# A change to a kernel

A Trainium2 kernel in raw Bass. Each change is traced through the code before it is run; then its result is given, and at the end why.

## The inputs

From the reference program:

~~~python
D_MODEL = 1024
BATCH = 1
SEQ = 1024
DEPTH = 1
DEC_BATCH = 1
DEC_SEQ = 32
PAST_LEN = 256
CHUNK = 64
Q_BLOCK = 128
SB_HEADS = 8
SB_HEAD_DIM = 64
DIFF_HEADS = 4
DIFF_HEAD_DIM = 64
SB_WIDTH = SB_HEADS * SB_HEAD_DIM
DIFF_WIDTH = DIFF_HEADS * 2 * DIFF_HEAD_DIM
MIX_WIDTH = SB_WIDTH + DIFF_WIDTH
IN_WIDTH = 3 * SB_WIDTH + 3 * DIFF_WIDTH
D_FF = 2816
RMS_EPS = 1e-6
LAMBDA_STD = 0.1
kernel_name = 'hymba_stickbreak_diffattn_macaron_step'
_drawn_inputs = setup_inputs
def setup_inputs(seed: int = 0) -> dict:
    key = jax.random.key(seed)
    ks = iter(jax.random.split(key, 40))
    f32 = jnp.float32
    def nrm(shape, scale=1.0):
        return jax.random.normal(next(ks), shape, f32) * scale
    def gain(shape):
        return 1.0 + 0.05 * nrm(shape)
    L = DEPTH
    sb_c = (L, DEC_BATCH, PAST_LEN, SB_HEADS, SB_HEAD_DIM)
    d_c = (L, DEC_BATCH, PAST_LEN, DIFF_HEADS, 2 * DIFF_HEAD_DIM)
    return {
        'x_prompt': nrm((BATCH, SEQ, D_MODEL)),
        'x_sample': nrm((DEC_BATCH, DEC_SEQ, D_MODEL)),
        'cache_sb_k': nrm(sb_c),
        'cache_sb_v': nrm(sb_c),
        'cache_diff_k': nrm(d_c),
        'cache_diff_v': nrm(d_c),
        'ff1_pre_g': gain((L, D_MODEL)),
        'ff1_w_gate': nrm((L, D_MODEL, D_FF), D_MODEL ** -0.5),
        'ff1_w_up': nrm((L, D_MODEL, D_FF), D_MODEL ** -0.5),
        'ff1_w_down': nrm((L, D_FF, D_MODEL), D_FF ** -0.5),
        'ff1_post_g': gain((L, D_MODEL)),
        'mix_pre_g': gain((L, D_MODEL)),
        'w_in': nrm((L, D_MODEL, IN_WIDTH), D_MODEL ** -0.5),
        'lam_q1': nrm((L, DIFF_HEAD_DIM), LAMBDA_STD),
        'lam_k1': nrm((L, DIFF_HEAD_DIM), LAMBDA_STD),
        'lam_q2': nrm((L, DIFF_HEAD_DIM), LAMBDA_STD),
        'lam_k2': nrm((L, DIFF_HEAD_DIM), LAMBDA_STD),
        'subln_g': gain((L, 2 * DIFF_HEAD_DIM)),
        'w_out': nrm((L, MIX_WIDTH, D_MODEL), MIX_WIDTH ** -0.5),
        'mix_post_g': gain((L, D_MODEL)),
        'ff2_pre_g': gain((L, D_MODEL)),
        'ff2_w_gate': nrm((L, D_MODEL, D_FF), D_MODEL ** -0.5),
        'ff2_w_up': nrm((L, D_MODEL, D_FF), D_MODEL ** -0.5),
        'ff2_w_down': nrm((L, D_FF, D_MODEL), D_FF ** -0.5),
        'ff2_post_g': gain((L, D_MODEL)),
        'final_g': gain((L, D_MODEL)),
    }
def setup_inputs(seed=0):
    import zlib
    import numpy as np
    out = dict(_drawn_inputs(seed))
    spreads = {}
    factors = {'lam_k1': 2.672, 'ff2_post_g': 3.592}
    for name, (base, spread) in spreads.items():
        noise = np.random.default_rng([zlib.crc32(name.encode()), seed]).standard_normal(out[name].shape)
        drawn = base * np.exp(spread * noise) if base else spread * noise
        out[name] = __import__('jax').numpy.asarray(drawn.astype(out[name].dtype))
    for name, factor in factors.items():
        out[name] = (out[name] * factor).astype(out[name].dtype)
    return out
~~~

## The kernel

This version passes the check below. Parts that the changes do not touch are left out, as marked.

~~~python
import math
from contextlib import ExitStack
import numpy as np
import concourse.bass as bass
from concourse import mybir
P = 128
D_MODEL, SEQ, DEC_SEQ, PAST = 1024, 1024, 32, 256
D_FF = 2816
HEADS_SB, HEADS_DIFF, HD = 8, 4, 64
EPS = 1e-6
LAM_INIT = 0.8 - 0.6 * math.exp(-0.3 * 0)
T = SEQ + DEC_SEQ
NT, TT = 3, T // 3
KC = D_MODEL // P
FF_ITERS = D_FF // P // 2
FF_PIECES = 6
SB_UNITS = HEADS_SB * HD // P
DIFF_UNITS = HEADS_DIFF
UNITS = SB_UNITS + DIFF_UNITS
RING = 3
TP = SEQ + P
KCOLS = TP + PAST
KBLK = KCOLS // P
VW = 192
# ... lines 25 to 28 left out
PIECE_IN = PIECE_FF1 + FF_PIECES * FF_ITERS
# ... lines 30 to 32 left out
G_FF1_PRE, G_FF1_POST, G_MIX_PRE, G_MIX_POST, G_FF2_PRE, G_FF2_POST, G_FINAL = range(7)
# ... lines 34 to 75 left out
NQK, NV, NVT = 5, 4, 3
Q_PROMPT, K_PROMPT, Q_SAMPLE, K_SAMPLE, K_CACHE = range(NQK)
V_LOW, V_HIGH, V_SAMPLE, V_CACHE = range(NV)
# ... lines 79 to 85 stand in the diff
SUB_TILES = NT * (DIFF_UNITS - 1)
POST_DVE = 4
def v_pair(t, b, n):
    return t.rearrange("p (b x d) -> p b x d", x=3, d=HD)[:, b:b + n, 0:3:2, :]
def v_one(t, b, n):
# ... lines 91 to 93 left out
def v_in(layout, src, n):
    return src.rearrange("p (b x d) -> p b x d", x=2, d=HD) if layout is v_pair else src
def build(nc, xT, wg1, wu1, wd1, w_mix, wg2, wu2, wd2, k_cache, v_cache, gains_d, lam_d, consts_d, dist_d,
          yT_out, kv_out):
    ctx = ExitStack()
    with ctx:
        where = [1152]
        def at(name, shape, dt, offset=None):
            size = 4 * int(np.prod(shape[1:]))
            if offset is None:
                offset = where[0]
                where[0] += -(-size // 32) * 32
            return nc.alloc_sbuf_tensor_at(name, shape, dt, offset=offset)
        xh = at("xh", [P, KC, T], F32R)
        xl = at("xl", [P, KC, T], F32R)
        roots, squares = (at(n, [P, DIFF_UNITS, T], F32, 1152 + 4 * T * (SB_UNITS + c)) for n, c in (("roots", 0), ("squares", KC)))
        y_at = where[0]
# ... lines 111 to 119 left out
        gains = at("gains", [P, 7 * KC + 1], F32)
        lamv = at("lamv", [HD, 4], F32)
        lamp = at("lamp", [HD, 2], F32)
        lame = at("lame", [P, 2], F32)
        neglam = at("neglam", [P, 1], F32)
# ... lines 125 to 129 left out
        ident, ones, m01, mneg = cst[:, 0, :], cst[:, 1, :], cst[:, 4, :], cst[:, 5, :]
        shared = where[0]
        resid = at("resid", [P, KC, T], F32)
        rstd = at("rstd", [P, T], F32)
        sq = at("sq", [P, 2, T], F32)
        tmp = at("tmp", [P, 2, T], F32)
        hh = at("hh", [P, 2, T], F32R)
        hl = at("hl", [P, 2, T], F32R)
        where[0] = shared
        kh = at("kh", [P, KCOLS], F32R)
        kl = at("kl", [P, KCOLS], F32R)
# ... lines 141 to 149 stand in the diff
        sph = at("sph", [P, 2, 512], F32R)
        spl = at("spl", [P, 2, 512], F32R)
        wth = at("wth", [P, 2, 512], F32R)
# ... lines 153 to 162 left out
        where[0] = temps
# ... lines 164 to 168 left out
        psA = ctx.enter_context(nc.psum_tensor("psA", [P, 3, 512], F32))
        psB = ctx.enter_context(nc.psum_tensor("psB", [P, 3, 512], F32))
        psC = ctx.enter_context(nc.psum_tensor("psC", [P, 2, 512], F32))
        Z = [psA[:, 2, :], psB[:, 0, :]]
        S = [psB[:, 1, :], psB[:, 2, :]]
# ... lines 174 to 176 left out
        DS = [psB[:, 0:2, :], psC[:, 0:2, :]]
        DT, DO = psA[:, 2, :], psB[:, 2, :]
        DVT = psB[:, 1, 0:P]
        def sem(name):
            return ctx.enter_context(nc.semaphore(name))
# ... lines 182 to 188 stand in the diff
            sem("setup_v"), sem("lam_prod"), sem("lam_sum"), sem("lam_exp"), sem("lam_half"))
        zeroed, y_zero = sem("zeroed"), sem("y_zero")
        sq_ready, sums, ln_done, rstd_ready = sem("sq_ready"), sem("sums"), sem("ln_done"), sem("rstd_ready")
        t_ready, xh_ready, x_ready, r_ready = sem("t_ready"), sem("xh_ready"), sem("x_ready"), sem("r_ready")
        out_sq, out_sum, out_sums, scaled_v, scaled_p = (
            sem("out_sq"), sem("out_sum"), sem("out_sums"), sem("scaled_v"), sem("scaled_p"))
# ... lines 195 to 202 stand in the diff
            sem("arg_whole"),
            sem("sp_ready"), sem("sph_ready"), sem("spl_ready"))
        s_full, arg_ready, carried, wt_ready, wth_ready, wtl_ready, av_done, o_full, o_done = (
            sem("s_full"), sem("arg_ready"), sem("carried"), sem("wt_ready"), sem("wth_ready"), sem("wtl_ready"),
            sem("av_done"), sem("o_full"), sem("o_done"))
        dist_ready, ds_full, ds_read, nm_ready, de_done, rl_ready, c2_ready, e2_ready, dw_ready = (
            sem("dist_ready"), sem("ds_full"), sem("ds_read"), sem("nm_ready"), sem("de_done"), sem("rl_ready"),
            sem("c2_ready"), sem("e2_ready"), sem("dw_ready"))
        dt_full, dwh_ready, dwl_ready, dav_done, do_done = (
            sem("dt_full"), sem("dwh_ready"), sem("dwl_ready"), sem("dav_done"), sem("do_done"))
        sub_sq, sub_sum, sub_ln, sub_rstd, sub_t = (
            sem("sub_sq"), sem("sub_sum"), sem("sub_ln"), sem("sub_rstd"), sem("sub_t"))
        early_full, early_out, wo_full, wo_out = (
# ... lines 216 to 226 stand in the diff
            return roots[:, e, :]
        def sub_bank(m):
            return psA[:, m % 2, 0:TT] if m < SUB_TILES else (psC[:, 0, 0:TT], psC[:, 1, 0:TT], psA[:, 2, 0:TT])[m - SUB_TILES]
        def tile(t):
            return slice(t * TT, (t + 1) * TT)
# ... lines 232 to 235 left out
        class Piece:
            def __init__(self, n, i=0, per=0):
                self.slot = n % RING
                self.landed = 16 * (n // RING + 1) + (16 * (per // RING)) * i
                self.count = n + 1 + per * i
        @block.sync
        def _(sp):
# ... lines 243 to 252 left out
            def one(w, n):
                return w[bass.ds(n, 1), :, :].rearrange("o p c -> (o p) c")
            sp.dma_start(cst[:].rearrange("p a b -> p (a b)"), consts_d).then_inc(const_in, 16)
            sp.dma_start(gains[:], gains_d).then_inc(const_in, 16)
            sp.dma_start(lamv[:], lam_d).then_inc(lam_in, 16)
            for j, (w, n) in enumerate(ff_sources(wg1, wu1, wd1, 0)):
                load_piece(w[n, :, :], Piece(PIECE_FF1 + j), j)
                if j == 0:
                    for k in range(KC):
                        sp.dma_start(resid[:, k, :], xT[k, :, :]).then_inc(x_in[k], 16)
# ... lines 263 to 265 left out
            for j in range(3):
                load_piece(w_mix[j, :, :], Piece(PIECE_IN + j))
            for k in range(KC):
                sp.wait_ge(r_ready, k + 1)
                sp.dma_start(resid_dram[k, :, :], resid[:, k, :]).then_inc(spilled, 16)
# ... lines 271 to 299 stand in the diff
            for j in range(6, KC):
                load_piece(w_mix[3 * UNITS + j, :, :], Piece(PIECE_OUT + j))
            with sp.Fori(0, FF_ITERS) as i:
                for j, (w, n) in enumerate(ff_sources(wg2, wu2, wd2, i)):
                    load_piece(one(w, n), Piece(PIECE_FF2 + j, i, FF_PIECES))
            for k in range(KC):
                sp.wait_ge(t_ready, T_FINAL + k + 1)
                sp.dma_start(yT_out[k, :, :], y[:, k, :]).then_inc(y_stored, 16)
            sp.wait_ge(y_stored, 16 * KC)
            sp.wait_ge(kv_stored, 32 * UNITS)
        def split3(pe, out, wa, wb, xa, xb, start, stop, group=True):
            pe.matmul(out, wa, xa, start=start, stop=False, skip_group_check=not group)
            pe.matmul(out, wa, xb, start=False, stop=False, skip_group_check=not group)
# ... lines 313 to 323 stand in the diff
                                             start=(k == 0 and wa is wh and ra is rh),
                                             stop=(k == KC - 1 and wa is wl))
                return last
# ... lines 327 to 330 left out
            def stats(norm):
                for k in range(KC):
                    pe.wait_ge(sq_ready, KC * (norm // 2) + k + 1)
                    ones_product(k % 2, k == 0, k == KC - 1).then_inc(sums, 1)
            def out_stats(norm):
                n = norm // 2
                pe.wait_ge(out_sum, (KC - 2) * (n + 1))
# ... lines 338 to 344 stand in the diff
                    for out, c in ((psC[:, 0, :], slice(0, 512)), (psC[:, 1, :], slice(512, SEQ)), (spare, slice(SEQ, T))):
                        last = pe.matmul(out, ones, sq[:, k % 2, c], start=k == 0, stop=k == KC - 1)
                    last.then_inc(sums, 1)
                    pe.wait_ge(x_ready, x_base + k + 1)
                    for n, (wa, ra) in enumerate(((wh, xh), (wh, xl), (wl, xh))):
                        for t in range(NT):
                            last = pe.matmul(psA[:, t, 0:TT], wa[:, piece.slot, k, :], ra[:, k, tile(t)],
                                             start=(k, n) == (0, 0), stop=(k, n) == (KC - 1, 2))
                return last
            def ffn(base, i, n_it, norm=None, x_base=None):
                ii = i + n_it
                piece = [Piece(base + j, i, FF_PIECES) for j in range(FF_PIECES)]
                for j in range(2):
                    if j == 0:
                        pe.wait_ge(y_done, 8 * ii + 7)
# ... lines 360 to 367 stand in the diff
                        pe.wait_ge(y_done, 8 * ii + 8)
                    else:
                        pe.wait_ge(h_done, 6 * ii + 3)
                    dense(psB, piece[2 * j + 1], xh, xl).then_inc(fullB, 1)
                for d in range(KC):
                    ps, full = ((psA, fullA), (psB, fullB))[d % 2]
# ... lines 374 to 390 left out
            def proj_part(unit, f, part, parts):
                piece = Piece(PIECE_IN + f // 3, unit, 3)
                bank = psA[:, f % 2, 0:TT]
                if part == 0:
# ... lines 395 to 403 stand in the diff
                    last = pe.matmul(bank, wa[:, piece.slot, k, :], xa[:, k, (f % 3) * TT:(f % 3 + 1) * TT],
                                     start=(k, n) == todo[0], stop=(k, n) == todo[-1])
                if part == parts - 1:
                    last.then_inc(proj_full, 1)
            def sub_sums(e, tiles=range(NT)):
                pe.wait_ge(sub_sq, e + 1)
                for t in tiles:
# ... lines 411 to 413 left out
                    pe.matmul(sub_bank(m), ones, sub_squares(e)[:, tile(t)], start=True, stop=True).then_inc(sub_sum, 1)
# ... lines 415 to 444 left out
            def sb_unit(unit, mode):
                def scores(unit, n):
# ... lines 447 to 455 left out
                    kc = slice(s["kb"] * P, (s["kb"] + 1) * P)
# ... lines 457 to 514 left out
            def diff_unit(unit, head, filler):
                def scores(t):
# ... lines 517 to 520 left out
                    for m in range(2):
# ... lines 522 to 524 left out
                        for c in range(0, t["nk"], 512):
                            w = min(512, t["nk"] - c)
                            qc, kc = slice(t["q0"], t["q0"] + P), slice(t["k0"] + c, t["k0"] + c + w)
# ... lines 528 to 562 left out
                for tick in range(NTILE + 1):
# ... lines 564 to 580 left out
                    if t and len(t["groups"]) > 1:
                        values(t, 1, gn)
# ... lines 583 to 597 stand in the diff
            sb_unit(0, FIRST)
            with pe.Fori(1, SB_UNITS) as i:
                sb_unit(i, MIDDLE)
            sb_unit(SB_UNITS, TAIL)
            pe.drain().then_inc(unit_done, 1)
# ... lines 603 to 616 left out
            for n, d in enumerate(OUT_ORDER):
                ps = (psA, psB)[n % 2]
# ... lines 619 to 639 left out
        def _(act):
            def split_hi(piece):
                act.wait_ge(raw_in[piece.slot], piece.landed)
                act.activation(wh[:, piece.slot, :, :], raw[:, piece.slot, :, :], ACT.Copy).then_inc(w_hi, 1)
            def root(norm):
                act.activation(tiles3(rstd[:]), bank3(psA), ACT.Ln, scale=1.0 / D_MODEL, bias=EPS).then_inc(ln_done, 1)
                act.wait_ge(ln_done, norm + 1)
                act.activation(rstd[:], rstd[:], ACT.Exp, scale=-0.5).then_inc(rstd_ready, 1)
            def square(norm, k):
                if norm > 0 or k >= 2:
                    act.wait_ge(sums, KC * (norm // 2) + k - 1)
                act.activation(sq[:, k % 2, :], resid[:, k, :], ACT.Square).then_inc(sq_ready, 1)
            def stats(norm, r_base):
                for k in range(KC):
                    act.wait_ge(r_ready, r_base + k + 1)
# ... lines 655 to 672 stand in the diff
                act.activation(sq[:, min(k, 1), :], y[:, k if chunk is None else chunk, :], ACT.Square).then_inc(out_sq, 1)
            def out_root(norm):
                act.wait_ge(out_sums, norm // 2 + 1)
                root(norm)
            def ffn_norm(norm):
                act.preload_act_table_set("natural_log_exp_and_others")
# ... lines 679 to 688 stand in the diff
                def silu(j):
                    for t in range(NT):
                        act.wait_ge(gate_done, 6 * ii + 3 * j + t + 1)
                        act.activation(tmp[:, j, tile(t)], tmp[:, j, tile(t)], ACT.Silu).then_inc(silu_done, 1)
                def hidden_hi(j):
                    for t in range(NT):
                        c = slice(t * TT, (t + 1) * TT)
                        act.wait_ge(h_done, 6 * ii + 3 * j + t + 1)
                        act.activation(hh[:, j, c], tmp[:, j, c], ACT.Copy).then_inc(hh_done, 1)
# ... lines 698 to 706 left out
                if not last and late:
                    act.wait_ge(fullB, 6 * ii + 6)
# ... lines 709 to 721 stand in the diff
            ffn(PIECE_FF1, FF_ITERS - 1, 0, late=False)
            ffn_norm(1)
# ... lines 724 to 738 stand in the diff
                    last = act.activation(qh[:, 0:SEQ], qkv[:, 0, 0:SEQ], ACT.Copy)
                elif part == K_PROMPT:
                    act.wait_ge(proj_out, 9 * unit + 6)
                    last = act.activation(kh[:, 0:SEQ], qkv[:, 1, 0:SEQ], ACT.Copy)
                elif part == Q_SAMPLE and pair:
                    for h in range(2):
                        last = act.activation(sample_q(qsh, h), qkv[HD * h:HD * h + HD, 0, SEQ:T], ACT.Copy)
                elif part == Q_SAMPLE:
                    last = act.activation(qh[:, SEQ:TP], qkv[:, 0, SEQ:TP], ACT.Copy)
# ... lines 748 to 763 stand in the diff
                elif f == 2:
                    act.wait_ge(qk_lo, NQK * unit + Q_SAMPLE + 1)
                elif f == 3:
                    act.wait_ge(kv_stored, 32 * unit + 32)
                elif f == 5:
                    act.wait_ge(qk_lo, NQK * unit + K_SAMPLE + 1)
                elif f == 6:
                    act.wait_ge(vt_full, NVT * unit + NVT)
# ... lines 772 to 845 left out
            def diff_unit(unit, head, filler):
# ... lines 847 to 859 left out
                for tick in range(NTILE + 1):
# ... lines 861 to 879 left out
                    if tick == 0:
                        split_hi(Piece(PIECE_IN + 5, unit, 3))
# ... lines 882 to 889 stand in the diff
                            split_hi(Piece(PIECE_IN + 3 + tick // 3 - 1, unit + 1, 3))
                    if not filler:
                        if tick == 0:
                            act.wait_ge(do_done, NTILE * (DIFF_UNITS - 1))
# ... lines 894 to 919 left out
            act.wait_ge(do_done, NTILE * DIFF_UNITS)
# ... lines 921 to 925 left out
            act.wait_ge(kv_stored, 32 * UNITS)
# ... lines 927 to 929 left out
                act.wait_ge(wo_out, n + 1)
                out_square(3, n, d)
# ... lines 932 to 939 stand in the diff
            ffn_norm(5)
            out_root(5)
            stats(6, 2 * KC)
        @block.vector
        def _(dve):
            dve.sem_inc(y_done, 8)
            def split_lo(piece):
# ... lines 947 to 967 stand in the diff
                if k >= 2:
                    dve.wait_ge(out_sum, (KC - 2) * n + k - 1)
                dve.tensor_tensor(sq[:, 0, :], sq[:, 0, :], sq[:, 1, :], ALU.add).then_inc(out_sum, 1)
            def input_lo(g, x_base, k):
                dve.wait_ge(xh_ready, x_base + k + 1)
                dve.scalar_tensor_tensor(xl[:, k, :], resid[:, k, :], gains[:, KC * g + k:KC * g + k + 1],
                                         xh[:, k, :].bitcast(F32), ALU.mult, ALU.subtract).then_inc(x_ready, 1)
            def post(norm, g, low=None):
                n = norm // 2
                dve.wait_ge(rstd_ready, norm + 1)
                def add(k):
                    if k < POST_DVE:
                        dve.wait_ge(scaled_v, POST_DVE * n + k + 1)
                    else:
                        dve.wait_ge(scaled_p, (KC - POST_DVE) * n + k - POST_DVE + 1)
                    dve.scalar_tensor_tensor(resid[:, k, :], y[:, k, :], gains[:, KC * g + k:KC * g + k + 1],
                                             resid[:, k, :], ALU.mult, ALU.add).then_inc(r_ready, 1)
                for k in range(KC):
                    if k < POST_DVE:
                        dve.tensor_tensor(y[:, k, :], y[:, k, :], rstd[:], ALU.mult).then_inc(scaled_v, 1)
                    if k >= 1:
                        add(k - 1)
                    if k >= 2 and low:
                        low(k - 2)
                add(KC - 1)
                if low:
                    low(KC - 2)
                    low(KC - 1)
            def ffn(base, i, n_it, last=False, norm=None):
# ... lines 997 to 1021 left out
                for d in range(KC):
                    ps, full = ((psA, fullA), (psB, fullB))[d % 2]
# ... lines 1024 to 1027 left out
                    dve.tensor_tensor(tiles3(y[:, d, :]), bank3(ps), tiles3(y[:, d, :]), ALU.add).then_inc(y_done, 1)
                    if norm is not None and d >= 2:
                        square_sum(norm, d - 1)
# ... lines 1031 to 1036 stand in the diff
                dve.tensor_scalar(gains[:, KC * g:KC * g + KC], gains[:, KC * g:KC * g + KC], 0.5, None, ALU.mult).then_inc(setup_v, 1)
            dve.tensor_scalar(gains[:, G_SUBLN:G_SUBLN + 1], gains[:, G_SUBLN:G_SUBLN + 1], 1.0 - LAM_INIT, None,
                              ALU.mult).then_inc(setup_v, 1)
            dve.wait_ge(setup_v, 4)
            split_lo(Piece(0))
            for k in range(KC):
# ... lines 1043 to 1060 stand in the diff
                    return dve.tensor_tensor(o, src, hi.bitcast(F32), ALU.subtract)
                if part == Q_PROMPT:
                    last = low(ql[:, 0:SEQ], qkv[:, 0, 0:SEQ], qh[:, 0:SEQ])
                elif part == K_PROMPT:
                    last = low(kl[:, 0:SEQ], qkv[:, 1, 0:SEQ], kh[:, 0:SEQ])
                elif part == Q_SAMPLE and pair:
                    for h in range(2):
                        last = low(sample_q(qsl, h), qkv[HD * h:HD * h + HD, 0, SEQ:T], sample_q(qsh, h))
                elif part == Q_SAMPLE:
                    last = low(ql[:, SEQ:TP], qkv[:, 0, SEQ:TP], qh[:, SEQ:TP])
# ... lines 1071 to 1082 stand in the diff
                    s = STEPS[n]
                    if not s["diag"]:
                        first.then_inc(ready, 1)
# ... lines 1086 to 1105 left out
                    masked(unit, n, dve.tensor_tensor(zs_of(n), zs_of(n), S[s["bank"]][:, s["off"]:s["off"] + s["w"]],
                                                      ALU.subtract), zs_of(n), mneg, ALU.min, arg_whole, arg_ready)
# ... lines 1108 to 1151 left out
            def diff_unit(unit, head, filler):
# ... lines 1153 to 1166 left out
                def turned_lo(t, g, gn):
                    w = P * len(t["groups"][g])
                    dve.wait_ge(dwh_ready, NGRP * head + gn + 1)
                    dve.tensor_tensor(dwl[:, gn % 2, 0:w], DT[:, 0:w], dwh[:, gn % 2, 0:w].bitcast(F32),
                                      ALU.subtract).then_inc(dwl_ready, 1)
                def weights(t):
# ... lines 1173 to 1176 left out
                    dve.tensor_tensor(c2[:, s, :], rl[:, s, 1:2], neglam[:], ALU.mult).then_inc(c2_ready, 1)
                    dve.wait_ge(c2_ready, NTILE * head + i + 1)
                    dve.tensor_scalar(maps[:, s, 1, 0:t["nk"]], maps[:, s, 1, 0:t["nk"]], c2[:, s, :], None,
                                      ALU.mult).then_inc(e2_ready, 1)
                    dve.wait_ge(e2_ready, NTILE * head + i + 1)
                    dve.scalar_tensor_tensor(maps[:, s, 0, 0:t["nk"]], maps[:, s, 0, 0:t["nk"]], rl[:, s, 0:1],
                                             maps[:, s, 1, 0:t["nk"]], ALU.mult, ALU.add).then_inc(dw_ready, 1)
# ... lines 1184 to 1190 stand in the diff
                gn = 0
                for tick in range(NTILE + 2):
# ... lines 1193 to 1209 left out
                        weights(TILES[tick])
                    if tick == 0:
# ... lines 1212 to 1219 stand in the diff
                        if 2 <= tick <= DIFF_UNITS:
                            out_lo(SB_UNITS + tick - 2)
            dve.wait_ge(lam_half, 1)
# ... lines 1223 to 1229 left out
            dve.wait_ge(dist_in, 16)
# ... lines 1231 to 1258 left out
        def _(pool):
            pool.memset(y[:], 0.0).then_inc(y_zero, 1)
            def post(norm):
                pool.wait_ge(rstd_ready, norm + 1)
                for k in range(POST_DVE, KC):
                    pool.tensor_tensor(y[:, k, :], y[:, k, :], rstd[:], ALU.mult).then_inc(scaled_p, 1)
            def scale_silu(i, n_it):
                for m in range(2 * NT):
                    c = tmp[:, m // NT, tile(m % NT)]
                    pool.wait_ge(silu_done, 6 * (i + n_it) + m + 1)
                    pool.tensor_tensor(c, c, rstd[:, tile(m % NT)], ALU.mult).then_inc(scaled_silu, 1)
            pool.wait_ge(rstd_ready, 1)
            with pool.Fori(0, FF_ITERS) as i:
                scale_silu(i, 0)
# ... lines 1273 to 1278 stand in the diff
                pool.memset(gap, 0.0).then_inc(zeroed, 1)
# ... lines 1280 to 1285 stand in the diff
                pool.tensor_tensor(wl[:, piece.slot, :, :], raw[:, piece.slot, :, :], wh[:, piece.slot, :, :].bitcast(F32),
                                   ALU.subtract).then_inc(w_ready, 1)
            def qk_low(unit, part):
                pool.wait_ge(qk_hi, NQK * unit + part + 1)
                lo, hi = ((ql, qh), (kl, kh))[part]
                pool.tensor_tensor(lo[:, 0:SEQ], qkv[:, part, 0:SEQ], hi[:, 0:SEQ].bitcast(F32), ALU.subtract).then_inc(qk_lo, 1)
            def sb_unit(unit):
                for n in range(NSTEP):
# ... lines 1294 to 1315 stand in the diff
                d = SB_UNITS + e
                pool.tensor_tensor(sub_squares(e), y[:, d, :], y[:, d, :], ALU.mult).then_inc(sub_sq, 1)
            split_lo(Piece(PIECE_IN + 5, UNITS - 1, 3))
            for d in range(SB_UNITS):
                pool.wait_ge(xh_ready, 2 * KC + d + 1)
                pool.tensor_tensor(xl[:, d, :], y[:, d, :], xh[:, d, :].bitcast(F32), ALU.subtract).then_inc(x_ready, 1)
            post(3)
            pool.wait_ge(r_ready, 2 * KC)
            pool.memset(y[:], 0.0).then_inc(y_zero, 1)
            pool.wait_ge(rstd_ready, 5)
# ... lines 1326 to 1331 left out
    before = k < q
# ... lines 1333 to 1341 left out
def kernel(**inputs):
# ... lines 1343 to 1354 left out
    kc = np.concatenate([a["cache_sb_k"][0, 0].reshape(PAST, -1), a["cache_diff_k"][0, 0].reshape(PAST, -1)], axis=1)
# ... lines 1356 to 1390 left out
~~~

## The check

Each version is built for the chip and then run in the instruction-level simulator with its race detector on. The run must end, and the outputs must be finite and agree with the reference within bounds. A version can fail by a data race, a semaphore race, a deadlock, NaN or inf, wrong values, a read of memory that it has not written, or a refusal by the build. The simulator fills memory that was never written with NaN and refuses most reads of bytes that still belong to an earlier tile.

## Change 1, to the kernel above

~~~diff
--- before.py
+++ after.py
@@ -79,7 +79,7 @@
 TILES = diff_tiles()
 NTILE = len(TILES)
 NGRP = sum(len(t["groups"]) for t in TILES)
-T_SPLIT_MIX, T_SUB, T_FINAL = 0, KC, KC + DIFF_UNITS
+T_SUB, T_FINAL = 0, DIFF_UNITS
 EARLY = 2
 EARLY_TICK = 5
 OUT_ORDER = [0, EARLY, 1] + list(range(EARLY + 1, KC))
@@ -141,9 +141,11 @@
         qh = at("qh", [P, TP], F32R)
         ql = at("ql", [P, TP], F32R)
         vh = at("vh", [P, KBLK * VW], F32R)
+        v_raw = at("v_raw", [P, KBLK * VW], F32, where[0])
         vl = at("vl", [P, KBLK * VW], F32R)
         qkv = at("qkv", [P, 3, TP], F32)
-        kvc = at("kvc", [P, 2, PAST], F32, y_at + 4 * (KC - 1) * T)
+        kc = at("kc", [P, PAST], F32)
+        mix_rstd = at("mix_rstd", [P, T], F32, y_at + 4 * (KC - 1) * T)
         temps = where[0]
         zs = at("zs", [P, ZS, 512], F32)
         u = at("u", [P, US, 512], F32)
@@ -182,7 +184,7 @@
         const_in, lam_in = sem("const_in"), sem("lam_in")
         x_in = [sem(f"x_in{k}") for k in range(KC)]
         raw_in = [sem(f"raw_in{s}") for s in range(RING)]
-        cache_in, dist_in, resid_in = sem("cache_in"), sem("dist_in"), sem("resid_in")
+        cache_in, cache_v_in, dist_in, resid_in = sem("cache_in"), sem("cache_v_in"), sem("dist_in"), sem("resid_in")
         spilled, kv_stored, y_stored = sem("spilled"), sem("kv_stored"), sem("y_stored")
         w_hi, w_ready = sem("w_hi"), sem("w_ready")
         setup_v, lam_prod, lam_sum, lam_exp, lam_half = (
@@ -195,8 +197,8 @@
         sample_ln, gate_done, scaled_silu = sem("sample_ln"), sem("gate_done"), sem("scaled_silu")
         fullA, fullB, silu_done, h_done, hh_done, hl_done, y_done = (
             sem("fullA"), sem("fullB"), sem("silu_done"), sem("h_done"), sem("hh_done"), sem("hl_done"), sem("y_done"))
-        proj_full, proj_out, vt_full, unit_done = (
-            sem("proj_full"), sem("proj_out"), sem("vt_full"), sem("unit_done"))
+        proj_full, proj_raw, proj_out, vt_full, unit_done = (
+            sem("proj_full"), sem("proj_raw"), sem("proj_out"), sem("vt_full"), sem("unit_done"))
         qk_hi, qk_lo, v_hi, v_lo = sem("qk_hi"), sem("qk_lo"), sem("v_hi"), sem("v_lo")
         z_full, zs_ready, u_ready, e_ready, l_ready, sp_whole, arg_whole, sp_ready, sph_ready, spl_ready = (
             sem("z_full"), sem("zs_ready"), sem("u_ready"), sem("e_ready"), sem("l_ready"), sem("sp_whole"),
@@ -216,11 +218,11 @@
             sem("early_full"), sem("early_out"), sem("wo_full"), sem("wo_out"))
         held = sem("held")
         block = ctx.enter_context(nc.Block())
-        def v_part(part, bank):
+        def v_part(part, v_out, bank):
             if part == V_CACHE:
-                return SEQ // P + 1, 2, kvc[:, 1, :]
+                return SEQ // P + 1, 2, v_out(v_raw, SEQ // P + 1, 2)
             n = 1 if part == V_SAMPLE else 4
-            return 4 * part, n, bank[:, 0:n * P]
+            return 4 * part, n, v_in(v_out, bank[:, 0:n * P], n)
         def sub_squares(e):
             return squares[:, e, :]
         def sub_rstd_of(e):
@@ -271,29 +273,31 @@
             for j in range(3, 6):
                 load_piece(w_mix[j, :, :], Piece(PIECE_IN + j))
             sp.wait_ge(spilled, 16 * KC)
-            def load_cache(unit):
-                sp.dma_start(kvc[:, 0, :], k_cache[bass.ds(unit, 1), :, :].rearrange("o p c -> (o p) c")).then_inc(cache_in, 16)
-                sp.dma_start(kvc[:, 1, :], v_cache[bass.ds(unit, 1), :, :].rearrange("o p c -> (o p) c")).then_inc(cache_in, 16)
-            def unit_dmas(unit, last=False):
+            def load_keys(unit):
+                sp.dma_start(kc[:], one(k_cache, unit)).then_inc(cache_in, 16)
+            def unit_dmas(unit, v_out, last=False):
                 for j in range(2):
                     load_piece(one(w_mix, 3 * unit + 6 + j), Piece(PIECE_IN + 6 + j, unit, 3))
                 sp.wait_ge(proj_out, 9 * unit + 9)
                 for j in range(2):
                     sp.dma_start(kv_out[bass.ds(2 * unit + j, 1), :, :].rearrange("o p c -> (o p) c"),
                                  qkv[:, 1 + j, 0:T]).then_inc(kv_stored, 16)
+                sp.wait_ge(v_hi, NV * unit + V_SAMPLE + 1)
+                for b in range(PAST // P):
+                    sp.dma_start(v_out(v_raw, SEQ // P + 1 + b, 1),
+                                 v_in(v_out, one(v_cache, unit)[:, b * P:(b + 1) * P], 1)).then_inc(cache_v_in, 16)
                 load_piece(one(w_mix, 3 * unit + 8), Piece(PIECE_IN + 8, unit, 3))
                 if not last:
                     sp.wait_ge(qk_lo, NQK * unit + K_CACHE + 1)
-                    sp.wait_ge(v_lo, NV * unit + V_CACHE + 1)
-                    load_cache(unit + 1)
-            load_cache(0)
+                    load_keys(unit + 1)
+            load_keys(0)
             with sp.Fori(0, SB_UNITS) as i:
-                unit_dmas(i)
+                unit_dmas(i, v_pair)
             sp.wait_ge(unit_done, 1)
             sp.dma_start(dist[:], dist_d).then_inc(dist_in, 16)
             with sp.Fori(SB_UNITS, UNITS - 1) as i:
-                unit_dmas(i)
-            unit_dmas(UNITS - 1, last=True)
+                unit_dmas(i, v_one)
+            unit_dmas(UNITS - 1, v_one, last=True)
             sp.wait_ge(unit_done, 1 + DIFF_UNITS)
             for k in range(KC):
                 sp.dma_start(resid[:, k, :], resid_dram[k, :, :]).then_inc(resid_in, 16)
@@ -313,11 +317,9 @@
             return pe.matmul(out, wb, xa, start=False, stop=stop, skip_group_check=not group)
         @block.tensor
         def _(pe):
-            def dense(ps, piece, rh, rl_, x_base=None):
+            def dense(ps, piece, rh, rl_):
                 pe.wait_ge(w_ready, piece.count)
                 for k in range(KC):
-                    if x_base is not None:
-                        pe.wait_ge(x_ready, x_base + k + 1)
                     for wa, ra in ((wh, rh), (wh, rl_), (wl, rh)):
                         for t in range(NT):
                             last = pe.matmul(ps[:, t, 0:TT], wa[:, piece.slot, k, :], ra[:, k, t * TT:(t + 1) * TT],
@@ -338,7 +340,7 @@
                 ones_product(0, True, False)
                 pe.wait_ge(out_sq, KC * (n + 1))
                 ones_product(1, False, True).then_inc(out_sums, 1)
-            def first_gate(piece, norm, x_base):
+            def first_product(piece, norm, x_base):
                 pe.wait_ge(w_ready, piece.count)
                 for k in range(KC):
                     pe.wait_ge(sq_ready, KC * (norm // 2) + k + 1)
@@ -360,8 +362,8 @@
                     else:
                         pe.wait_ge(gate_done, 6 * ii + 3)
                     if j == 0 and norm is not None:
-                        first_gate(piece[0], norm, x_base).then_inc(fullA, 1)
-                        pe.wait_ge(sample_ln, norm // 4 + 1)
+                        first_product(piece[0], norm, x_base).then_inc(fullA, 1)
+                        pe.wait_ge(sample_ln, norm // 2 + 1)
                     else:
                         dense(psA, piece[2 * j], xh, xl).then_inc(fullA, 1)
                     if j == 0:
@@ -395,9 +397,9 @@
                     if f % 3 == 0:
                         pe.wait_ge(w_ready, piece.count)
                     if f >= 2:
-                        pe.wait_ge(proj_out, 9 * unit + f - 1)
+                        pe.wait_ge(proj_raw, 9 * unit + f - 1)
                     elif f == 0 and not (isinstance(unit, int) and unit == 0):
-                        pe.wait_ge(proj_out, 9 * unit)
+                        pe.wait_ge(proj_raw, 9 * unit)
                 todo = [(k, n) for k in range(KC) for n in range(3)]
                 for k, n in todo[part * len(todo) // parts:(part + 1) * len(todo) // parts]:
                     wa, xa = ((wh, xh), (wh, xl), (wl, xh))[n]
@@ -583,15 +585,15 @@
                         gn += 1
                 pe.drain().then_inc(unit_done, 1)
             pe.wait_ge(const_in, 32)
+            pe.wait_ge(lam_prod, 1)
+            pe.matmul(psC[:, 0, 0:2], ones[0:HD, :], lamp[:], start=True, stop=True).then_inc(lam_sum, 1)
             ffn(PIECE_FF1, 0, 0, 0, 0)
             with pe.Fori(1, FF_ITERS) as i:
                 ffn(PIECE_FF1, i, 0)
             pe.wait_ge(y_done, 8 * FF_ITERS + 7)
             out_stats(1)
-            pe.wait_ge(lam_prod, 1)
-            pe.matmul(psC[:, 0, 0:2], ones[0:HD, :], lamp[:], start=True, stop=True).then_inc(lam_sum, 1)
-            stats(2)
-            dense(psA, Piece(PIECE_IN), xh, xl, KC).then_inc(proj_full, 3)
+            first_product(Piece(PIECE_IN), 2, KC).then_inc(proj_full, 3)
+            pe.wait_ge(sample_ln, 2)
             dense(psB, Piece(PIECE_IN + 1), xh, xl).then_inc(proj_full, 3)
             for f in range(6, 9):
                 proj_part(0, f, 0, 1)
@@ -655,18 +657,17 @@
                     square(norm, k)
                 act.wait_ge(sums, KC * (norm // 2 + 1))
                 root(norm)
-            def ffn_input(norm, g, k):
+            def input_hi(norm, g, k):
                 square(norm, k)
                 act.activation(xh[:, k, :], resid[:, k, :], ACT.Copy,
                                scale=gains[:, KC * g + k:KC * g + k + 1]).then_inc(xh_ready, 1)
-            def ffn_root(norm):
+            def input_root(norm, rstd=rstd):
                 act.wait_ge(sums, KC * (norm // 2 + 1))
                 act.activation(rstd[:, SEQ:T], spare, ACT.Ln, scale=1.0 / D_MODEL, bias=EPS).then_inc(sample_ln, 1)
                 act.activation(rstd[:, 0:SEQ], psC[:].rearrange("p a b -> p (a b)"), ACT.Ln, scale=1.0 / D_MODEL,
                                bias=EPS).then_inc(ln_done, 1)
                 act.wait_ge(ln_done, norm + 1)
                 act.activation(rstd[:], rstd[:], ACT.Exp, scale=-0.5).then_inc(rstd_ready, 1)
-                act.preload_act_table_set("silu_and_others")
             def out_square(norm, k, chunk=None):
                 if k >= 2:
                     act.wait_ge(out_sum, (KC - 2) * (norm // 2) + k - 1)
@@ -679,10 +680,6 @@
                 for k in range(KC):
                     act.wait_ge(y_done, 8 * (norm // 4 + 1) * FF_ITERS + k + 1)
                     out_square(norm, k)
-            def x_hi(t_base):
-                for k in range(KC):
-                    act.wait_ge(t_ready, t_base + k + 1)
-                    act.activation(xh[:, k, :], tmp[:, k % 2, :], ACT.Copy).then_inc(xh_ready, 1)
             def ffn(base, i, n_it, last=False, late=True):
                 ii = i + n_it
                 piece = [Piece(base + j, i, FF_PIECES) for j in range(2 * FF_PIECES)]
@@ -709,13 +706,16 @@
                     split_hi(piece[7])
                     split_hi(piece[8])
             act.preload_act_table_set("natural_log_exp_and_others")
+            act.wait_ge(lam_sum, 1)
+            act.activation(lame[:], psC[:, 0, 0:2], ACT.Exp).then_inc(lam_exp, 1)
             split_hi(Piece(0))
             act.wait_ge(const_in, 32)
             for k in range(KC):
                 act.wait_ge(x_in[k], 16)
-                ffn_input(0, G_FF1_PRE, k)
+                input_hi(0, G_FF1_PRE, k)
             split_hi(Piece(1))
-            ffn_root(0)
+            input_root(0)
+            act.preload_act_table_set("silu_and_others")
             split_hi(Piece(2))
             with act.Fori(0, FF_ITERS - 1) as i:
                 ffn(PIECE_FF1, i, 0)
@@ -724,15 +724,15 @@
             split_hi(Piece(PIECE_IN + 1))
             out_root(1)
             split_hi(Piece(PIECE_IN + 2))
-            stats(2, 0)
-            act.wait_ge(lam_sum, 1)
-            act.activation(lame[:], psC[:, 0, 0:2], ACT.Exp).then_inc(lam_exp, 1)
-            x_hi(T_SPLIT_MIX)
+            for k in range(KC):
+                act.wait_ge(r_ready, k + 1)
+                input_hi(2, G_MIX_PRE, k)
+            input_root(2, mix_rstd)
             def proj_evac(unit, f, bank=None):
                 act.wait_ge(proj_full, 9 * unit + f + 1)
                 bank = psA[:, f % 2, 0:TT] if bank is None else bank
                 act.activation(qkv[:, f // 3, (f % 3) * TT:(f % 3 + 1) * TT], bank, ACT.Copy,
-                               scale=HD ** -0.5 if f < 3 else 1.0).then_inc(proj_out, 1)
+                               scale=HD ** -0.5 if f < 3 else 1.0).then_inc(proj_raw, 1)
             def qk_high(unit, part, pair=True):
                 if part == Q_PROMPT:
                     act.wait_ge(proj_out, 9 * unit + 3)
@@ -748,16 +748,16 @@
                 elif part == K_SAMPLE:
                     last = act.activation(kh[:, SEQ:TP], qkv[:, 1, SEQ:TP], ACT.Copy)
                 else:
-                    act.wait_ge(cache_in, 32 * unit + 32)
-                    last = act.activation(kh[:, TP:KCOLS], kvc[:, 0, :], ACT.Copy)
+                    act.wait_ge(cache_in, 16 * unit + 16)
+                    last = act.activation(kh[:, TP:KCOLS], kc[:], ACT.Copy)
                 last.then_inc(qk_hi, 1)
             def v_high(unit, part, v_out, bank=None):
                 if part == V_CACHE:
-                    act.wait_ge(cache_in, 32 * unit + 32)
+                    act.wait_ge(cache_v_in, 32 * unit + 32)
                 else:
                     act.wait_ge(vt_full, NVT * unit + part + 1)
-                b, n, src = v_part(part, bank)
-                act.activation(v_out(vh, b, n), v_in(v_out, src, n), ACT.Copy).then_inc(v_hi, 1)
+                b, n, src = v_part(part, v_out, bank)
+                act.activation(v_out(vh, b, n), src, ACT.Copy).then_inc(v_hi, 1)
             def next_evac(unit, f):
                 if f == 0:
                     act.wait_ge(qk_lo, NQK * unit + K_PROMPT + 1)
@@ -882,8 +882,9 @@
                         qk_high(unit, Q_SAMPLE, pair=False)
                     elif tick == 1:
                         qk_high(unit, K_SAMPLE)
+                        qk_high(unit, K_CACHE)
+                    elif tick == 3:
                         v_high(unit, V_CACHE, v_one)
-                        qk_high(unit, K_CACHE)
                     if filler and 0 < tick < NTILE:
                         next_evac(unit, tick - 1)
                         if tick % 3 == 0:
@@ -932,8 +933,9 @@
             out_root(3)
             for k in range(KC):
                 act.wait_ge(r_ready, KC + k + 1)
-                ffn_input(4, G_FF2_PRE, k)
-            ffn_root(4)
+                input_hi(4, G_FF2_PRE, k)
+            input_root(4)
+            act.preload_act_table_set("silu_and_others")
             with act.Fori(0, FF_ITERS - 1) as i:
                 ffn(PIECE_FF2, i, FF_ITERS)
             ffn(PIECE_FF2, FF_ITERS - 1, FF_ITERS, last=True)
@@ -947,21 +949,6 @@
                 dve.wait_ge(w_hi, piece.count)
                 dve.tensor_tensor(wl[:, piece.slot, :, :], raw[:, piece.slot, :, :], wh[:, piece.slot, :, :].bitcast(F32),
                                   ALU.subtract).then_inc(w_ready, 1)
-            def x_split(norm, g, x_base):
-                dve.wait_ge(rstd_ready, norm + 1)
-                def scaled(k):
-                    if k >= 2:
-                        dve.wait_ge(x_ready, x_base + k - 1)
-                    dve.scalar_tensor_tensor(tmp[:, k % 2, :], resid[:, k, :], gains[:, KC * g + k:KC * g + k + 1],
-                                             rstd[:], ALU.mult, ALU.mult).then_inc(t_ready, 1)
-                def low(k):
-                    dve.wait_ge(xh_ready, x_base + k + 1)
-                    dve.tensor_tensor(xl[:, k, :], tmp[:, k % 2, :], xh[:, k, :].bitcast(F32), ALU.subtract).then_inc(x_ready, 1)
-                for k in range(KC):
-                    scaled(k)
-                    if k >= 1:
-                        low(k - 1)
-                low(KC - 1)
             def square_sum(norm, k):
                 n = norm // 2
                 dve.wait_ge(out_sq, KC * n + k + 1)
@@ -1031,6 +1018,10 @@
                 if norm is None:
                     split_lo(piece[7])
                     split_lo(piece[8])
+            dve.wait_ge(lam_in, 16)
+            dve.tensor_tensor(lamp[:], lamv[:, 0:2], lamv[:, 2:4], ALU.mult).then_inc(lam_prod, 1)
+            dve.wait_ge(lam_exp, 1)
+            dve.scalar_tensor_tensor(neglam[:], lame[:, 1:2], LAM_INIT, lame[:, 0:1], ALU.subtract, ALU.subtract).then_inc(lam_half, 1)
             dve.wait_ge(const_in, 32)
             dve.tensor_copy(tri[:], cst[:, 2:4, :]).then_inc(setup_v, 1)
             for g in (G_FF1_POST, G_FF2_POST):
@@ -1043,18 +1034,13 @@
                 input_lo(G_FF1_PRE, 0, k)
             split_lo(Piece(1))
             split_lo(Piece(2))
-            dve.wait_ge(lam_in, 16)
-            dve.tensor_tensor(lamp[:], lamv[:, 0:2], lamv[:, 2:4], ALU.mult).then_inc(lam_prod, 1)
             dve.wait_ge(rstd_ready, 1)
             with dve.Fori(0, FF_ITERS - 1) as i:
                 ffn(PIECE_FF1, i, 0)
             ffn(PIECE_FF1, FF_ITERS - 1, 0, norm=1)
             split_lo(Piece(PIECE_IN + 1))
-            post(1, G_FF1_POST)
+            post(1, G_FF1_POST, lambda k: input_lo(G_MIX_PRE, KC, k))
             split_lo(Piece(PIECE_IN + 2))
-            x_split(2, G_MIX_PRE, KC)
-            dve.wait_ge(lam_exp, 1)
-            dve.scalar_tensor_tensor(neglam[:], lame[:, 1:2], LAM_INIT, lame[:, 0:1], ALU.subtract, ALU.subtract).then_inc(lam_half, 1)
             def qk_low(unit, part, pair=True):
                 dve.wait_ge(qk_hi, NQK * unit + part + 1)
                 def low(o, src, hi):
@@ -1071,12 +1057,12 @@
                 elif part == K_SAMPLE:
                     last = low(kl[:, SEQ:TP], qkv[:, 1, SEQ:TP], kh[:, SEQ:TP])
                 else:
-                    last = low(kl[:, TP:KCOLS], kvc[:, 0, :], kh[:, TP:KCOLS])
+                    last = low(kl[:, TP:KCOLS], kc[:], kh[:, TP:KCOLS])
                 last.then_inc(qk_lo, 1)
             def v_low(unit, part, v_out, bank=None):
                 dve.wait_ge(v_hi, NV * unit + part + 1)
-                b, n, src = v_part(part, bank)
-                dve.tensor_tensor(v_out(vl, b, n), v_in(v_out, src, n), v_out(vh, b, n).bitcast(F32),
+                b, n, src = v_part(part, v_out, bank)
+                dve.tensor_tensor(v_out(vl, b, n), src, v_out(vh, b, n).bitcast(F32),
                                   ALU.subtract).then_inc(v_lo, 1)
             def sb_unit(unit, mode):
                 def masked(unit, n, first, out, table, op, whole, ready):
@@ -1184,7 +1170,7 @@
                 def output(t, gn):
                     dve.wait_ge(dav_done, NGRP * head + gn)
                     if t["i"] == 0 and not filler:
-                        dve.wait_ge(qk_lo, NQK * unit + K_CACHE + 1)
+                        dve.wait_ge(proj_out, 9 * UNITS)
                     dve.tensor_copy(y[:, bass.ds(unit, 1), t["q0"]:t["q0"] + t["nq"]],
                                     DO[:, (t["i"] % 2) * P:(t["i"] % 2) * P + t["nq"]].rearrange("p (o c) -> p o c", o=1)
                                     ).then_inc(do_done, 1)
@@ -1212,8 +1198,9 @@
                         qk_low(unit, Q_SAMPLE, pair=False)
                     elif tick == 1:
                         qk_low(unit, K_SAMPLE)
+                        qk_low(unit, K_CACHE)
+                    elif tick == 3:
                         v_low(unit, V_CACHE, v_one)
-                        qk_low(unit, K_CACHE)
                     if not filler:
                         if 1 <= tick < DIFF_UNITS:
                             sub_scale(tick - 1)
@@ -1273,6 +1260,7 @@
             post(1)
             pool.wait_ge(spilled, 16 * KC)
             pool.wait_ge(x_ready, 2 * KC)
+            pool.wait_ge(rstd_ready, 3)
             pool.memset(qkv[:, :, T:TP], 0.0).then_inc(zeroed, 1)
             for v in (vh, vl):
                 gap = v[:, :].bitcast(F32).rearrange("p (b x d) -> p b x d", x=3, d=HD)[:, :, 1, :]
@@ -1280,6 +1268,10 @@
             pool.wait_ge(setup_v, 4)
             for q in (qsh, qsl):
                 pool.memset(q[:].bitcast(F32), 0.0).then_inc(zeroed, 1)
+            def scale_proj(unit, f):
+                pool.wait_ge(proj_raw, 9 * unit + f + 1)
+                o = qkv[:, f // 3, tile(f % 3)]
+                pool.tensor_tensor(o, o, mix_rstd[:, tile(f % 3)], ALU.mult).then_inc(proj_out, 1)
             def split_lo(piece):
                 pool.wait_ge(w_ready, piece.count - 1)
                 pool.wait_ge(w_hi, piece.count)
@@ -1294,22 +1286,32 @@
                     pool.wait_ge(zs_ready, NSTEP * unit + n + 1)
                     pool.sem_inc(held, 1)
                     pool.tensor_scalar(u_of(n), zs_of(n), U_CLAMP, -3.0e38, ALU.min, ALU.max).then_inc(u_ready, 1)
+                    if n == 0:
+                        scale_proj(unit, 8)
+                    elif n > 3 and n % 3 == 1:
+                        scale_proj(unit + 1, n // 3 - 1)
                     if n == 2:
                         split_lo(Piece(PIECE_IN + 5, unit, 3))
-                    elif n > 9 and n % 9 == 1:
+                    elif n > 9 and n % 9 == 2:
                         split_lo(Piece(PIECE_IN + 3 + n // 9 - 1, unit + 1, 3))
                     elif n == NBIG:
                         qk_low(unit + 1, Q_PROMPT)
                     elif n == NBIG + 1:
                         qk_low(unit + 1, K_PROMPT)
+            for f in range(8):
+                scale_proj(0, f)
             with pool.Fori(0, SB_UNITS) as i:
                 sb_unit(i)
             with pool.Fori(SB_UNITS, UNITS - 1) as i:
+                scale_proj(i, 8)
                 split_lo(Piece(PIECE_IN + 5, i, 3))
-                for j in range(2):
-                    split_lo(Piece(PIECE_IN + 3 + j, i + 1, 3))
+                for f in range(8):
+                    scale_proj(i + 1, f)
+                    if f % 3 == 2:
+                        split_lo(Piece(PIECE_IN + 3 + f // 3, i + 1, 3))
                 for j in range(2):
                     qk_low(i + 1, j)
+            scale_proj(UNITS - 1, 8)
             pool.wait_ge(do_done, NTILE * (DIFF_UNITS - 1))
             pool.wait_ge(proj_out, 9 * UNITS)
             for e in range(DIFF_UNITS - 1):
~~~

### Trace

1. Inventory, in diff order.
   - `T_SUB, T_FINAL` drop by KC, the `t_ready` base.
   - `v_raw` is placed at vl's offset, `kc` after `qkv`, and `mix_rstd` on y chunk 7. `kvc` goes.
   - New semaphores: `cache_v_in`, `proj_raw`.
   - `v_part` returns a ready-shaped source.
   - SP splits the K and V cache loads.
   - PE: `dense` loses `x_base`, `first_gate` becomes `first_product`, `sample_ln` counts by `norm // 2`, bank reuse waits on `proj_raw`, and the lambda matmul moves first.
   - ACT: `x_hi` goes, `input_hi`/`input_root` also serve norm 2, lambda exp moves first, and evacuations increment `proj_raw`. V_CACHE moves to diff tick 3.
   - DVE: `x_split` goes, `post(1)` gains `input_lo`, lambda moves first, and the y write waits on `proj_out`.
   - Pool: an extra `rstd_ready` wait, `scale_proj`, and a shifted `split_lo`.

2. Lambda start. DVE waits `lam_in` 16, increments `lam_prod`, then waits `lam_exp`. PE waits `const_in` 32 and `lam_prod` 1, writes psC[:,0,0:2] and increments `lam_sum`. ACT waits `lam_sum` before Exp and only then runs `split_hi(Piece(0))`. There is no cycle, because the SP loads of constants and `lamv` wait for nothing. Could norm 0 overwrite psC before Exp reads it? `first_product` waits `w_ready`, and DVE reaches its `split_lo(Piece(0))` only past `wait_ge(lam_exp, 1)`. That wait closes it.

3. Algebra. xh/xl now hold resid*gain without rstd. Each projection column is a token, so multiplying `qkv[:, f // 3, tile(f % 3)]` by `mix_rstd[:, tile(f % 3)]` restores the norm. The q factor HD^-0.5 commutes with this. K and V are stored after `wait_ge(proj_out, 9 * unit + 9)`, that is, after scaling. Values agree.

4. Norm 2 counts. `ln_done` and `rstd_ready` reach 3. `sample_ln` runs 1, 2, 3 for norms 0, 2, 4. PE waits `norm // 2 + 1`, giving 1 and 3 in ffn, and the literal 2 in the mixer. `sums` gets one increment per k, as `stats` gave. `t_ready` loses its eight x_split increments and the bases drop by eight: consistent.

5. Does norm 2 deadlock? DVE runs add(0), add(1), low(0). ACT's k=0 needs `r_ready` 1, and k=2 needs `sums` 9. PE's k=0 ones product needs only `sq_ready` 9, then `x_ready` 9 from low(0). For the last trip, ACT k=7 needs `r_ready` 8 and `sums` 14. The latter needs PE's k=5, after `x_ready` 13 from low(4), which precedes add(7). Every wait is met by earlier work.

6. PSUM at norm 2. `out_stats(1)` fills the banks that `root(1)` reads in psA. `first_product` starts after `sq_ready` 9, hence after `r_ready` 1, `rstd_ready` 2 and that Ln. psB's final y read is `y_done` 96, which `out_square` k=7 awaited before `out_sq` 8. psB dense waits `sample_ln` 2; `spare` is defined in left-out lines, but this is the same guard that ffn uses. Later psC use is reached past `proj_raw` waits, which ACT increments after `input_root`. Clean.

7. `mix_rstd` at `y_at + 4*(KC-1)*T` is 4224 bytes, exactly y chunk 7. ACT writes it after `r_ready` 8, so add(7) has read the chunk. Pool reads it after `wait_ge(rstd_ready, 3)`. The next writer is DVE `output` for unit 7, at tile 0 behind `wait_ge(proj_out, 9 * UNITS)`, and 72 is the increment of `scale_proj(UNITS - 1, 8)`. Units 4 to 6 write chunks 4 to 6. Closed at both ends.

8. `kc`, relative to `shared`: kh and kl 11264, qh and ql to 20480, vh to 28928, vl to 37376, qkv to 51200, kc to 52224. The FFN layout has resid to 33792, rstd to 38016, sq to 46464 and tmp to 54912. So kc overlaps tmp. `load_keys(0)` follows `spilled` 128, therefore `r_ready` 8, therefore all of FF1. With x_split gone, tmp has no later use there. kc's next load waits `qk_lo` 5u+5, past both readers. `cache_in` is 16u+16, one full DMA per unit.

9. qkv overlaps rstd and sq. The first evacuation needs `proj_full`, reached after all eight `sums` products and after `r_ready` 8. The `rstd` readers finished by then. Pool's gap memsets also have `spilled`, `x_ready` 16 and `rstd_ready` 3 before them. kh and qh writes wait `proj_out`, which Pool raises after those waits.

10. `v_raw` is vl. V_CACHE names v_out(v_raw, 9, 2); the DMAs fill blocks 9 and 10, each +16, and ACT waits 32u+32, the full count. ACT copies to vh, then DVE writes vl = v_raw - vh in place with identical access patterns. The DMA leaves v_pair's zero gap untouched: both sides are [P,1,2,64]. For v_one the definition is left out; old code paired it with `v_in` unchanged, so the shape fits.

11. Can the V DMA overwrite vl still read by the previous unit? SP waits `v_hi` 4u+3, thus `vt_full` 3u+3, a PE increment. TensorE matmuls complete in program order by the Trainium skill's TensorE page. For diff units PE drains between units, so this closes. For stick-breaking units a TAIL mode exists, so earlier value products may be issued inside the next call. Whether they precede the V_SAMPLE transpose is in left-out lines. The printed lines show no violation, and this stays the riskiest place.

12. Pool schedule. `n > 3 and n % 3 == 1` gives n=4, 7, ..., 25 for f=0..7. That fits 24 big steps plus three sample steps, though STEPS is left out. `split_lo` at n=11 and 20 keeps pieces 3 and 4. K_PROMPT needs f=5 at n=19, before qk_low at n=25. f=8 follows u for n=0; ACT's evacuation slot is left out. Before the loop, f=0..7 of unit 0 need ACT and PE start-up work.

13. Diff pool order is f8, piece 5, f0..2, piece 3, f3..5, piece 4, f6, f7. ACT at tick t evacuates t-1, then splits at ticks 3 and 6, the same sequence. V_CACHE at tick 3 precedes `next_evac` f=2. Its DMA needs V_SAMPLE, which came before V_CACHE's old tick-1 slot by the counts. K_CACHE stays after K_SAMPLE. No cycle is visible.

14. PE's `proj_raw` bank waits cover ACT's PSUM read. Pool touches only SBUF, legal for GpSimd. Space grows by 1024 bytes; zs and u counts are left out, so no total can be formed.

15. Weighing: no certain fault appears. The riskiest access is the V cache DMA into vl, held by `sp.wait_ge(v_hi, NV * unit + V_SAMPLE + 1)`. After it comes Pool's blocking on `proj_raw` in stick-breaking units. The forecast is a pass, with a data race or a deadlock as the alternatives.

Verdict before the run: it passes the check (chance of passing: 70 in 100).

### Result

The version passed the check.

## Why change 1 passed

A near version failed with a data race:

~~~text
RaceCondition: Single-core race (core 0)
WRITE(qkv_84) without proper synchronization with prior op READ(sq_73) which is PE instruction #4857, but this WRITE is only synchronized with PE instructions through #4846.
Prior Instruction I-1546 :  PE Matmult out=[dt.float32@psC_set+512:[[1024, 128], [1, 512]]] in=[dt.float32@sq_73_set+512:[[2112, 128], [1, 512]], dt.float32@cst_57_set+128:[[768, 128], [1, 128]]] start_tensor_calc=False stop_tensor_calc=False tile_size=(128, 128) tile_position=(0, 0) 
Current Instruction I-9671 :  PL Memset wait:S[x_ready]>=16 out=[dt.float32@qkv_84_set+1056:[[3456, 128], [1152, 3], [1, 96]]] mode=Const constant=0  update:S[zeroed]++1
~~~

From that version to this one:

~~~diff
--- before.py
+++ after.py
@@ -1261,4 +1261,5 @@
             pool.wait_ge(spilled, 16 * KC)
             pool.wait_ge(x_ready, 2 * KC)
+            pool.wait_ge(rstd_ready, 3)
             pool.memset(qkv[:, :, T:TP], 0.0).then_inc(zeroed, 1)
             for v in (vh, vl):
@@ -1298,5 +1299,4 @@
                     elif n == NBIG + 1:
                         qk_low(unit + 1, K_PROMPT)
-            pool.wait_ge(rstd_ready, 3)
             for f in range(8):
                 scale_proj(0, f)
~~~

The Pool memset of `qkv[:, :, T:TP]` lands on bytes that were `sq` during norm 2. Counted from `shared`, qkv starts at 37376, so row 0's pad is 41600 to 41984. The message's PE read, `sq[:, 0, 512:1024]`, covers 40064 to 42112.

`x_ready` 16 does not order that read. It implies ACT's k=7 square, which waited only for `sums` 14, so for PE's products up to k=5. The k=6 product reads `sq` slot 0 after that; it is likely the read named. `spilled` does not order that k=6 product either.

`pool.wait_ge(rstd_ready, 3)` before the memset does order it. ACT's `input_root` waits `sums` 16 before the Ln and Exp that raise `rstd_ready` to 3. The near version had this same wait only before `scale_proj(0, f)`, after the memsets, and the message shows the memset waiting on `x_ready` alone. In the kernel before the change, `x_split` waited `rstd_ready` 3 before raising `x_ready`, so `x_ready` 16 carried the order.

The deciding rule, taken from the code and the message, is that bytes that another engine reuses under a new name need a wait that implies every earlier reader finished. The Trainium skill's overview likewise calls unsynced access by independent engines a hazard. Chip behaviour of the near version: not run.

The trace in hindsight. The forecast was right. Step 9 decided it: it lists `rstd_ready` 3 ahead of the memsets, which closes the race. It does not say that `x_ready` 16 reaches only `sums` 14, so it does not single out the one wait that matters; step 15 ranks the V cache DMA as riskiest instead. Step 9's overlap list is incomplete: qkv ends at 51200, past tmp's start at 46464.

Steps 11 and 12 rested on left-out lines (the stick-breaking value order, `STEPS`, ACT's evacuation slots), and step 12's "24 big steps plus three sample steps" is a guess. The pass settles those doubts for the simulator only.

To carry over. When a change moves a wait out of a producer's path, recount what each semaphore still implies, and check the first write into memory that reuses the old buffer's bytes against the last reader on every engine.
